# A change to a kernel

A Trainium2 kernel in Tile. Each change is traced through the code before it is run; then its result is given, and at the end why.

## The inputs

From the reference program:

~~~python
D_MODEL = 1024
BATCH = 1
SEQ = 256
DEPTH = 2
N_HEADS = 8
N_KV_HEADS = 2
HEAD_DIM = 64
Q_PER_KV = N_HEADS // N_KV_HEADS
ATTN_WIDTH = N_HEADS * HEAD_DIM
KV_WIDTH = N_KV_HEADS * HEAD_DIM
N_BRANCH = 3
CMP_LEN = 32
CMP_STRIDE = 16
CMP_HIDDEN = 128
SEL_LEN = 64
SEL_TOPK = 16
N_LOCAL_SEL = 2
WINDOW = 512
Q_BLOCK = 64
CONV_WIDTH = D_MODEL // 2
CONV_KERNEL = 31
MIX_WIDTH = ATTN_WIDTH + CONV_WIDTH
IN_WIDTH = ATTN_WIDTH + 6 * KV_WIDTH + N_HEADS * N_BRANCH + 2 * CONV_WIDTH
ROPE_THETA = 500000.0
ROPE_DIM = HEAD_DIM // 4
D_FF = 7 * D_MODEL // 2
N_EXPERTS = 8
TOP_K = 2
MOE_BLOCK = 128
EPS = 1e-6
MEM_LEN = 256
MLA_HEADS = 6
MLA_NOPE = 64
MLA_ROPE = 32
MLA_V = 64
MLA_Q_RANK = 256
MLA_KV_RANK = 128
ROPE_THETA_2 = 10000.0
DIFF_HEADS = 6
DIFF_HD = 32
MOBA_HEADS = 4
MOBA_HD = 64
MOBA_BLOCK = 256
MOBA_TOPK = 3
MOBA_Q_CHUNK = 32
Q_BLOCK_2 = 128
CROSS_HEADS = 4
CROSS_HD = D_MODEL // CROSS_HEADS
D_FF_2 = 4 * D_MODEL
NEG = -1e30
N_ALIBI = DIFF_HEADS + MOBA_HEADS
def setup_inputs(seed=0):
    out = dict(first_inputs(seed))
    for name, value in second_inputs(seed + 1).items():
        if name != "x":
            out[name + "_2"] = value
    return out
def setup_inputs(seed=0):
    import zlib
    import numpy as np
    out = dict(_drawn_inputs(seed))
    spreads = {}
    factors = {'q_norm_g': 4.873,
     'k_norm_g': 3.84,
     'cmp_pos_k': 6.464,
     'attn_norm_2': 4.487,
     'mla_q_norm_2': 8.0,
     'mla_kv_norm_2': 8.0,
     'diff_lambda_q1_2': 5.278,
     'diff_lambda_k1_2': 8.0,
     'diff_sub_norm_2': 7.083,
     'cross_norm_2': 8.0,
     'mem_norm_2': 8.0,
     'mlp_norm_2': 2.89,
     'final_norm_2': 2.845}
    for name, (base, spread) in spreads.items():
        noise = np.random.default_rng([zlib.crc32(name.encode()), seed]).standard_normal(out[name].shape)
        drawn = base * np.exp(spread * noise) if base else spread * noise
        out[name] = jnp.asarray(drawn.astype(out[name].dtype))
    for name, factor in factors.items():
        out[name] = (out[name] * factor).astype(out[name].dtype)
    return out
~~~

## The kernel

This version passes the check below. Parts that the changes do not touch are left out, as marked.

~~~python
import math
from collections import deque
from contextlib import ExitStack, nullcontext
import numpy as np
import concourse.bass as bass
import concourse.tile as tile
from concourse import mybir
from concourse._compat import with_exitstack
from concourse.masks import make_identity
import concourse._compat as _compat
def _warn_once_fixed(msg, *args, **kwargs):
    pass
# ... lines 13 to 18 left out
FT = mybir.dt.float32
FR = mybir.dt.float32r
I32 = mybir.dt.int32
AF = mybir.ActivationFunctionType
OP = mybir.AluOpType
AX = mybir.AxisListType
PSUM = bass.MemoryType.PSUM
S = 256
D = 1024
HD = 64
NCMP = 15
# ... lines 30 to 60 left out
        self.n, self.hi, self.lo, self.raw = n, hi, lo, raw
class Stream:
    RAW, SPL, LAG = 4, 5, 1
# ... lines 64 to 86 left out
    def load(self):
        while self.nd < len(self.todo) and self.live < self.RAW:
            name, c = self.todo[self.nd]
            u, w = self.spec(name)
            t = self.pool.tile([128, 2048], FT, name="raw", tag="raw", bufs=self.RAW)
# ... lines 92 to 101 left out
    def pump(self, lag=None):
# ... lines 103 to 106 left out
        while self.nu < len(self.order) and self.nu < self.nf + self.SPL - lag:
            name, i, raw = self.order[self.nu]
# ... lines 109 to 112 left out
            if raw:
# ... lines 114 to 116 left out
            src = self.chunks[key][:, (i % u) * w:(i % u + 1) * w]
            hi = self.pool.tile([128, 1024], FR, name="whi", tag="whi", bufs=self.SPL)
            lo = self.pool.tile([128, 1024], FR, name="wlo", tag="wlo", bufs=self.SPL)
            self.nc.scalar.activation(hi[:, :w], src, AF.Copy)
# ... lines 121 to 123 left out
            eng.tensor_tensor(lo[:, :w], src, hi[:, :w].bitcast(FT), op=OP.subtract)
            self.split[self.nu] = Unit(self.nu, hi, lo, None)
            self.nu += 1
            self.ended(key)
    def take(self, name, i, raw=False):
        if self.recording:
            self.order.append((name, i, raw))
            return Unit(0, Any_(), Any_(), Any_())
        assert self.order[self.nt] == (name, i, raw), (self.order[self.nt], name, i)
        self.pump(1)
        if self.nu <= self.nt:
            self.pump(0)
        assert self.nu > self.nt, (name, i)
        x = self.split.pop(self.nt)
        x.key = name, i // self.spec(name)[0]
        self.nt += 1
        return x
    def free(self, x):
        if self.recording:
            return
        assert x.n == self.nf
        self.nf += 1
        if x.raw is not None:
            self.ended(x.key)
        self.pump()
class Kernel:
    def __init__(self, ctx, tc, nc, a, order):
        self.tc, self.nc, self.a = tc, nc, a
        self.mock = order is None
        self.big = ctx.enter_context(tc.tile_pool(name="big", bufs=1))
        self.st = Stream(nc, self.big, a, order)
# ... lines 155 to 166 stand in the diff
    def fill(self, n, after):
        todo = [self.fq.popleft() for i in range(min(n, len(self.fq)))]
        with nullcontext() if self.mock else self.tc.issue_after(after.ins):
            for f in todo:
                f()
    def consts(self, ctx):
        nc, a = self.nc, self.a
        c = ctx.enter_context(self.tc.tile_pool(name="consts", bufs=1))
        self.c = c
        self.x = [c.tile([128, D], FT, name=f"x{t}") for t in range(2)]
        for t in range(2):
            nc.sync.dma_start(self.x[t], a["x"][t * 128:(t + 1) * 128])
        self.load_gain()
        self.st.pump()
        self.ident = c.tile([128, 128], FT, name="ident")
        if not self.mock:
            make_identity(nc, self.ident)
        self.mexp = c.tile([128, 24], FT, name="mexp")
        nc.vector.memset(self.mexp, -0.5)
    def consts2(self):
# ... lines 187 to 189 left out
        nc.gpsimd.affine_select(self.cm[:, 128:], self.cm[:, 128:], pattern=[[-1, 128]],
                                compare_op=OP.is_ge, fill=BIG, base=0, channel_multiplier=1)
        self.mc = c.tile([128, 2, NCMP], FT, name="mc")
        nc.gpsimd.memset(self.mc, 0.0)
        for t in range(2):
            nc.gpsimd.affine_select(self.mc[:, t], self.mc[:, t], pattern=[[-16, NCMP]],
                                    compare_op=OP.is_ge, fill=BIG, base=128 * t - 31,
# ... lines 197 to 199 left out
        nc.gpsimd.affine_select(self.rv[:, 0:1], self.rv[:, 0:1], pattern=[[0, 1]],
                                compare_op=OP.is_ge, fill=0.0, base=-31, channel_multiplier=1)
        self.before = c.tile([128, 128], FT, name="before")
        nc.gpsimd.memset(self.before, 1.0)
        nc.gpsimd.affine_select(self.before, self.before, pattern=[[1, 128]],
                                compare_op=OP.is_gt, fill=0.0, base=0, channel_multiplier=-1)
        self.ones = c.tile([128, 128], FT, name="ones")
        nc.gpsimd.memset(self.ones, 1.0)
        self.slot = c.tile([128, 128], FT, name="slot")
        nc.gpsimd.iota(self.slot, pattern=[[1, 128]], base=0, channel_multiplier=0,
                       allow_small_or_imprecise_dtypes=True)
# ... lines 211 to 216 left out
    def column(self, name, srcs):
# ... lines 218 to 220 left out
        for t, (src, n) in enumerate(srcs):
            nc.scalar.dma_start(ti[:n, t:t + 1], src)
            nc.vector.tensor_copy(tf[:n, t:t + 1], ti[:n, t:t + 1])
        return tf
    def rope_table(self, name, pos, P, half, theta):
# ... lines 226 to 261 left out
            g = self.big.tile([128, D], FT, name="gB", tag="gB", bufs=1)
# ... lines 263 to 273 left out
    def rstd(self, ss, n, inv, name="rs"):
        nc = self.nc
        ms = self.small([128, 24], name + "m")
        rs = self.small([128, 24], name)
# ... lines 278 to 282 left out
    def norm_rows(self, xt, g, ahead=None):
        nc = self.nc
        ss = self.small([128, 2], "nss")
        ms = self.small([128, 1], "nrm")
        r = self.small([128, 1], "nr")
        xn = self.big.tile([128, D], FT, name="xn", tag="xn", bufs=2)
        hs = [slice(h * 512, (h + 1) * 512) for h in range(2)]
        with self.tc.high_priority(offset=self.AHEAD if ahead is None else ahead):
# ... lines 291 to 297 left out
    def pair(self, pool, shape, name, bufs=1):
        return (pool.tile(shape, FR, name=name + "h", tag=name + "h", bufs=bufs),
                pool.tile(shape, FR, name=name + "l", tag=name + "l", bufs=bufs))
    def split(self, dst, idx, src):
        hi, lo = dst[0][idx], dst[1][idx]
        self.nc.scalar.activation(hi, src, AF.Copy)
        self.nc.vector.tensor_tensor(lo, src, hi.bitcast(FT), op=OP.subtract)
    def transposed(self, xn, hT, t, ahead=None):
        nc = self.nc
        with self.tc.high_priority(offset=self.AHEAD if ahead is None else ahead):
            for h in range(2):
                p = self.ps("tr")
# ... lines 310 to 314 left out
    def norm(self, xs, gname, tag="hT"):
        g = self.gain(gname)
        hT = self.pair(self.big, [128, 8, S], tag)
        for t in range(2):
            xn = self.norm_rows(xs[t], g)
            self.transposed(xn, hT, t)
        self.load_gain()
        return hT
    def mm3(self, out, L, R, start, stop):
        mm = self.nc.tensor.matmul
        mm(out, L[0], R[0], start=start, stop=False)
        mm(out, L[0], R[1], start=False, stop=False)
        mm(out, L[1], R[0], start=False, stop=stop)
    def ws(self, out, name, i, hT):
        u = self.st.take(name, i)
        for k in range(8):
            sl = slice(k * 128, (k + 1) * 128)
            W = (u.hi[:, sl], u.lo[:, sl])
            self.mm3(out, W, (hT[0][:, k], hT[1][:, k]), k == 0, k == 7)
        self.st.free(u)
    def wm(self, outs, name, i0, hT, n, kper, kn=8):
        for i in range(kn // kper):
            u = self.st.take(name, i0 + i)
            for kc in range(kper):
                k = i * kper + kc
                sl = slice(kc * n, (kc + 1) * n)
                for t, o in enumerate(outs):
                    tk = slice(t * 128, (t + 1) * 128)
                    self.mm3(o, (hT[0][:, k, tk], hT[1][:, k, tk]), (u.hi[:, sl], u.lo[:, sl]),
                             k == 0, k == kn - 1)
            self.st.free(u)
    def out_proj(self, name, mT):
        for h in range(2):
            o = [self.ps("acc") for t in range(2)]
            self.wm(o, name, 4 * h, mT, 512, 2)
            for t in range(2):
                xs = self.x[t][:, h * 512:(h + 1) * 512]
                self.nc.vector.tensor_tensor(xs, o[t], xs, op=OP.add)
    def rope(self, view, tab, n, half, P=128):
        nc = self.nc
        cs, sn = tab
        m1 = self.small([128, 192], "rm1", 2)
        m2 = self.small([128, 192], "rm2", 2)
        m1, m2 = (m[:P, :n * 2 * half].rearrange("p (n d) -> p n d", n=n) for m in (m1, m2))
        nc.vector.tensor_tensor(m1, view, cs[:P, None, :].to_broadcast([P, n, 2 * half]), op=OP.mult)
        nc.vector.tensor_tensor(m2[:, :, :half], view[:, :, half:], sn[:P, None, :half].to_broadcast([P, n, half]), op=OP.mult)
        nc.vector.tensor_tensor(m2[:, :, half:], view[:, :, :half], sn[:P, None, half:].to_broadcast([P, n, half]), op=OP.mult)
        nc.vector.tensor_tensor(view, m1, m2, op=OP.add)
    def mixer1(self, l):
        nc, a = self.nc, self.a
        L = str(l)
        with ExitStack() as cx:
            w = cx.enter_context(self.tc.tile_pool(name="mix" + L, bufs=1, reuse_waits="tile"))
            gt = w.tile([128, 768], FT, name="gt")
            nc.scalar.dma_start(gt, self.row("gqk" + L, 768))
            gcm = w.tile([128, 128], FT, name="gcm")
            nc.scalar.dma_start(gcm, self.row("gcm" + L, 128))
            cw = w.tile([128, 4, 31], FT, name="cw")
            nc.scalar.dma_start(cw, a["conv_w" + L])
            cv = w.tile([128, 12], FT, name="cv")
            nc.scalar.dma_start(cv, a["conv_v" + L])
            cpos = w.tile([128, 2, 16], FT, name="cpos")
            nc.scalar.dma_start(cpos, a["cmp_pos" + L])
            w2 = w.tile([128, 2, HD], FT, name="w2")
            nc.scalar.dma_start(w2, a["cmp_w2" + L])
            hT = self.norm(self.x, "an" + L)
            if l == 0:
                self.consts2()
# ... lines 383 to 413 stand in the diff
                    nc.tensor.transpose(p[:, j * 128:(j + 1) * 128], qk[:, 2 * j:2 * j + 2].rearrange("p h d -> p (h d)"), self.ident)
                nc.scalar.activation(qT[t], p.rearrange("p (j q) -> p j q", j=4), AF.Copy)
# ... lines 416 to 447 stand in the diff
            kcT = w.tile([128, NCMP], FT, name="kcT")
            vc = w.tile([128, 128], FT, name="vc")
            for kv in range(2):
                c2 = w.tile([128, 2, S], FT, name="c2", tag="t2", bufs=3)
                for g in range(2):
                    src = pc[g * HD:(g + 1) * HD, kv * S:(kv + 1) * S]
                    nc.scalar.activation(c2[:HD, g], src, AF.Copy)
                    nc.scalar.activation(c2[HD:, g, :S - 1], src[:, 1:], AF.Copy)
                B = w.tile([128, 16, 2, NCMP], FT, name="B", bufs=1)
                if self.mock:
                    src = Any_()
                else:
                    v = c2[:, :, :]
                    src = bass.AP(tensor=v.tensor, offset=v.offset, ap=[v.ap[0], [2, 16], [S, 2], [16, NCMP]])
                for g in range(2):
# ... lines 463 to 476 stand in the diff
                    nc.vector.tensor_copy(vc[:NCMP], p[:NCMP, :128])
                    continue
                sq = self.small([128, 2, HD], "csq", 1)
                nc.scalar.activation(sq[:NCMP], p[:NCMP, :128].rearrange("p (g d) -> p g d", g=2), AF.Square)
                ss = self.small([128, 2], "css", 1)
                nc.vector.tensor_reduce(ss[:NCMP], sq[:NCMP], axis=AX.X, op=OP.add)
                rs = self.rstd(ss[:NCMP], (NCMP, 2), 1.0 / HD, "cr")
                kc = self.small([128, 2, HD], "kc", 1)
                nc.vector.tensor_tensor(kc[:NCMP], p[:NCMP, :128].rearrange("p (g d) -> p g d", g=2),
# ... lines 486 to 492 stand in the diff
            mT = self.pair(self.big, [128, 8, S], "hT")
# ... lines 494 to 499 stand in the diff
                self.grain("sc", 2)
            self.conv_end(w, acc, cv, mT)
            self.wo_half("wo" + L, o, mT, 1)
            self.add(o)
    def wo_half(self, name, o, mT, part):
        for h in range(2):
            for i in range(2 * part, 2 * part + 2):
                u = self.st.take(name, 4 * part + 2 * h + i - 2 * part)
                for kc in range(2):
                    k = 2 * i + kc
                    sl = slice(kc * 512, (kc + 1) * 512)
                    for t in range(2):
                        tk = slice(t * 128, (t + 1) * 128)
                        self.mm3(o[t][h], (mT[0][:, k, tk], mT[1][:, k, tk]), (u.hi[:, sl], u.lo[:, sl]), k == 0, k == 7)
                self.st.free(u)
    def attend1(self, w, t, qT, kT, V, gates):
        nc = self.nc
        nk = 128 * (t + 1)
        gv = gates[:, t].rearrange("p (h b) -> p h b", b=3)
        po = self.ps("o")
        for g in range(2):
            nm = self.small([128, 4, 2], "nm")
# ... lines 522 to 528 stand in the diff
                for b in range(2):
                    mark = nc.vector.tensor_tensor_reduce(P[:, b, :nk], p[:, b * nk:(b + 1) * nk], self.cm[:, 256 - nk:], 1.0, 3e38,
                                                          OP.add, OP.min, nm[:, j, b:b + 1])
                self.fill(self.F1, mark)
                for b in range(2):
                    nc.scalar.activation(P[:, b, :nk], P[:, b, :nk], AF.Exp, bias=nm[:, j, b:b + 1], scale=-1.0,
                                         accum_out=sm[:, j, b:b + 1])
# ... lines 536 to 545 stand in the diff
                for kc in range(t + 1):
                    p = self.ps("tr")
                    for j in range(4):
                        nc.tensor.transpose(p[:, j * 128:(j + 1) * 128], Ps[j][:, b, kc * 128:(kc + 1) * 128], self.ident)
                    T = w.tile([128, 512], FT, name="PT", bufs=4)
                    nc.scalar.activation(T, p, AF.Copy)
                    nc.tensor.matmul(po[g * HD:(g + 1) * HD], V[:, kc, b, g * HD:(g + 1) * HD], T, start=first, stop=False)
                    first = False
        return po
    def attend_cmp(self, w, t, qT, kcT, vc, gates, po, mT):
        nc = self.nc
        sc = w.tile([128, 2, 4, NCMP], FT, name="sc", bufs=2)
        for g in range(2):
            p = self.ps("tr")
            for j in range(4):
                nc.tensor.matmul(p[:, j * 16:j * 16 + NCMP], qT[g * HD:(g + 1) * HD, j], kcT[g * HD:(g + 1) * HD], start=True, stop=True)
            nc.vector.tensor_tensor(sc[:, g], p[:, :64].rearrange("p (j n) -> p j n", j=4)[:, :, :NCMP],
                                    self.mc[:, t, None, :].to_broadcast([128, 4, NCMP]), op=OP.add)
        s8 = sc.rearrange("p g j n -> p (g j) n")
        m = self.small([128, 8], "cm8")
        nc.vector.tensor_reduce(m, s8, axis=AX.X, op=OP.min)
        nc.vector.tensor_tensor(s8, m[:, :, None].to_broadcast([128, 8, NCMP]), s8, op=OP.subtract)
        nc.scalar.activation(s8, s8, AF.Exp)
        dn = self.small([128, 8], "cd8")
        nc.vector.tensor_reduce(dn, s8, axis=AX.X, op=OP.add)
        nc.vector.tensor_scalar(dn, dn, TINY, None, op0=OP.max)
        nc.vector.reciprocal(dn, dn)
        gv = gates[:, t].rearrange("p (h b) -> p h b", b=3)
        nc.vector.scalar_tensor_tensor(dn, dn, self.rv[:, t:t + 1], gv[:, :, 0], op0=OP.mult, op1=OP.mult)
        mark = nc.vector.tensor_tensor(s8, s8, dn[:, :, None].to_broadcast([128, 8, NCMP]), op=OP.mult)
        for g in range(2):
            p = self.ps("tr")
            for j in range(4):
                nc.tensor.transpose(p[:NCMP, j * 128:(j + 1) * 128], sc[:, g, j], self.ident)
            T = w.tile([128, 512], FT, name="PTc", tag="t2", bufs=3)
            nc.scalar.activation(T[:NCMP], p[:NCMP], AF.Copy)
            nc.tensor.matmul(po[g * HD:(g + 1) * HD], vc[:NCMP, g * HD:(g + 1) * HD], T[:NCMP], start=False, stop=True)
        self.split(mT, (slice(None), slice(0, 4), slice(t * 128, (t + 1) * 128)), po.rearrange("p (j q) -> p j q", j=4))
        return mark
    def conv_end(self, w, acc, cv, mT):
        nc = self.nc
        pb = [self.ps("sc") for j in range(2)]
        pt = [pb[j // 2][:, (j % 2) * S:(j % 2 + 1) * S] for j in range(4)]
        for t in range(2):
            p = self.ps("tr")
            for j in range(4):
                nc.tensor.transpose(p[:, j * 128:(j + 1) * 128], acc[:, j, t * 128:(t + 1) * 128], self.ident)
            st = self.small([128, 6], "bst")
            nc.vector.bn_stats(st, p)
            mv = self.small([128, 2], "bmv")
            nc.vector.bn_aggr(mv, st)
            rs = self.rstd(mv[:, 1:2], (None, 1), 1.0, "lr")
            y = w.tile([128, 512], FT, name="ly", tag="t2", bufs=3)
            nc.vector.tensor_scalar(y, p, mv[:, 0:1], rs, op0=OP.subtract, op1=OP.mult)
            for j in range(4):
                nc.tensor.transpose(pt[j][:, t * 128:(t + 1) * 128], y[:, j * 128:(j + 1) * 128], self.ident)
        for j in range(4):
            y = self.small([128, S], "sg", 2)
            nc.scalar.activation(y, pt[j], AF.Silu, scale=cv[:, 4 + j:5 + j], bias=cv[:, 8 + j:9 + j])
            self.split(mT, (slice(None), 4 + j), y)
    def ffn(self, l):
        nc = self.nc
        hT = self.norm(self.x, f"fn{l}")
        self.grain("sc")
        with ExitStack() as cx:
            w = cx.enter_context(self.tc.tile_pool(name=f"ffn{l}", bufs=1, reuse_waits="tile"))
            y = [[self.ps(("acc", "o")[t]) for h in range(2)] for t in range(2)]
# ... lines 613 to 615 left out
                p = self.ps(("sc", "tr")[f % 2])
# ... lines 617 to 632 left out
    def down(self, y, name, f, A, nf):
        u = self.st.take(name, f)
        for t in range(2):
            sl = slice(t * 128, (t + 1) * 128)
# ... lines 637 to 640 left out
    def add(self, y):
# ... lines 642 to 645 left out
    def mlp(self, l):
        nc = self.nc
        hT = self.norm(self.x, f"ml{l}")
# ... lines 649 to 652 left out
            y = [[self.ps(("acc", "o")[t]) for h in range(2)] for t in range(2)]
# ... lines 654 to 656 left out
                p = self.ps(("sc", "tr")[f2 % 2])
# ... lines 658 to 675 left out
    def moe(self):
        nc = self.nc
        a = self.a
        with ExitStack() as cx:
# ... lines 680 to 683 left out
            R = self.pair(self.big, [128, 8, S], "hT")
            R = [r.rearrange("p (t k) q -> p t (k q)", t=2) for r in R]
            pl = self.ps("acc")
            for t in range(2):
                xn = self.norm_rows(self.x[t], g)
                self.split(R, (slice(None), t), xn)
                for h in range(2):
                    p = self.ps("tr")
# ... lines 692 to 737 left out
            pr = self.ps("acc")
# ... lines 739 to 751 left out
            def gather(e):
                Sx = w.tile([128, 2, 128], FR, name="S", bufs=2)
# ... lines 754 to 759 left out
                    p = self.ps("tr")
# ... lines 761 to 767 left out
                p = self.ps("tr")
                ST = w.tile([128, 2, 128], FR, name="ST", bufs=2)
# ... lines 770 to 774 left out
                sg = self.small([128, 1], "sgate", 2)
                nc.vector.tensor_copy(sg, p[:, 256:257])
                state[e] = hg, ST, sg
            def expert(e, nxt):
                hg, ST, sg = state[e]
# ... lines 780 to 782 left out
                    o = [self.ps(("sc", "acc")[i]) for i in range(2)]
# ... lines 784 to 797 left out
                    p = self.ps("tr")
# ... lines 799 to 838 left out
                        p = self.ps("tr")
# ... lines 840 to 846 left out
    def more_slots(self, w, e, R, rk, gate):
# ... lines 848 to 850 left out
        Sx = w.tile([128, 2, 128], FR, name="S", bufs=2)
# ... lines 852 to 857 left out
            p = self.ps("tr")
# ... lines 859 to 864 left out
        p = self.ps("tr")
        ST = w.tile([128, 2, 128], FT, name="STo")
# ... lines 867 to 871 left out
        sg = self.small([128, 1], "sgo", 1)
        nc.vector.tensor_copy(sg, p[:, 256:257])
        y = [self.ps("acc") for h in range(2)]
        for c in range(7):
            o = [self.ps("sc") for i in range(2)]
# ... lines 877 to 887 left out
            p = self.ps("tr")
# ... lines 889 to 892 left out
            for c2 in range(2):
                W = self.big.tile([128, 2048], FT, name="Wo", tag="eTh", bufs=1)
                nc.sync.dma_start(W, a["md"][(e * 7 + c) * 2 + c2])
                for kc in range(2):
                    k = 2 * c2 + kc
                    f = 4 * c + k
                    for h in range(2):
                        nc.tensor.matmul(y[h], A[:, k * 128:(k + 1) * 128], W[:, kc * D + h * 512:kc * D + (h + 1) * 512],
                                         start=f == 0, stop=f == 27)
        Y = w.tile([128, 2, 512], FT, name="Yo")
        for h in range(2):
            nc.scalar.activation(Y[:, h], y[h], AF.Copy, scale=sg)
        for t in range(2):
            for h in range(2):
                p = self.ps("tr")
                nc.tensor.matmul(p, ST[:, t], Y[:, h], start=True, stop=True)
                xs = self.x[t][:, h * 512:(h + 1) * 512]
                nc.vector.tensor_tensor(xs, p, xs, op=OP.add)
    def alibi(self, pool):
        nc = self.nc
        pr = self.big.tile([128, 2 * S], FT, name="posr", tag="xn", bufs=2)[:, :S]
# ... lines 914 to 916 left out
        dist = self.big.tile([128, 2, S], FT, name="dist", tag="xn", bufs=2)
# ... lines 918 to 921 left out
        for h in range(10):
            x = pool.tile([128, 384], FT, name=f"al{h}", tag=f"al{h}")
            nc.vector.scalar_tensor_tensor(x[:, :128], dist[:, 0, :128], SLOPES[h], self.cm[:, 128:], op0=OP.mult, op1=OP.add)
            nc.vector.scalar_tensor_tensor(x[:, 128:], dist[:, 1], SLOPES[h], self.cm, op0=OP.mult, op1=OP.add)
            self.tab.append((x[:, :128], x[:, 128:]))
    def softmax(self, w, p, tab, nk, i, nm, sm):
        nc = self.nc
        P = w.tile([128, S], FT, name="P", bufs=6)
        nc.vector.tensor_tensor_reduce(P[:, :nk], p[:, :nk], tab, 1.0, 3e38, OP.add, OP.min, nm[:, i:i + 1])
        nc.scalar.activation(P[:, :nk], P[:, :nk], AF.Exp, bias=nm[:, i:i + 1], scale=-1.0, accum_out=sm[:, i:i + 1])
        return P
    def mixer2(self, l, pool):
        nc, a = self.nc, self.a
        L = str(l)
        lam_init = 0.8 - 0.6 * math.exp(-0.3 * l)
        with ExitStack() as cx:
            w = cx.enter_context(self.tc.tile_pool(name="mixb" + L, bufs=1, reuse_waits="tile"))
            gq = w.tile([128, 384], FT, name="gq")
            nc.scalar.dma_start(gq, self.row("mla_g" + L, 384))
            sub = w.tile([128, 384], FT, name="sub")
            nc.scalar.dma_start(sub, self.row("sub" + L, 384))
            lm = w.tile([128, 2, 2, 32], FT, name="lm")
            nc.scalar.dma_start(lm.rearrange("p a b c -> p (a b c)"), self.row("lam" + L, 128))
            hT = self.norm(self.x, "an2" + L)
            if l == 0:
                self.alibi(pool)
            else:
                self.grain("acc")
            nc.vector.tensor_scalar(sub, sub, 1.0 - lam_init, None, op0=OP.mult)
            le = self.small([128, 2], "le", 1)
            lt = self.small([128, 32], "lt", 1)
            for i in range(2):
                nc.vector.scalar_tensor_tensor(lt, lm[:, i, 0], 1.0, lm[:, i, 1], op0=OP.mult, op1=OP.mult, accum_out=le[:, i:i + 1])
            nc.scalar.activation(le, le, AF.Exp)
            nlam = self.small([128, 1], "nlam", 1)
# ... lines 957 to 963 stand in the diff
            cT = self.pair(w, [128, 3, S], "cT")
            kr = w.tile([128, 2, 32], FT, name="kr")
            for t in range(2):
                cn = w.tile([128, 384], FT, name="cn", tag="qa", bufs=1)
                ss = self.small([128, 2], "lss")
                nc.scalar.activation(cn[:, :256], pa[t][:, :256], AF.Square, accum_out=ss[:, 0:1])
                nc.scalar.activation(cn[:, 256:], pa[t][:, 256:384], AF.Square, accum_out=ss[:, 1:2])
                nc.vector.tensor_scalar(ss[:, 1:2], ss[:, 1:2], 2.0, None, op0=OP.mult)
                rs = self.rstd(ss, (None, 2), 1.0 / 256, "lr2")
                nc.vector.scalar_tensor_tensor(cn[:, :256], pa[t][:, :256], rs[:, 0:1], gq[:, :256], op0=OP.mult, op1=OP.mult)
                nc.vector.scalar_tensor_tensor(cn[:, 256:], pa[t][:, 256:384], rs[:, 1:2], gq[:, 256:], op0=OP.mult, op1=OP.mult)
                nc.vector.tensor_copy(kr[:, t], pa[t][:, 384:416])
                p = self.ps("tr")
                for k in range(3):
                    nc.tensor.transpose(p[:, k * 128:(k + 1) * 128], cn[:, k * 128:(k + 1) * 128], self.ident)
                self.split(cT, (slice(None), slice(None), slice(t * 128, (t + 1) * 128)), p[:, :384].rearrange("p (k q) -> p k q", k=3))
                self.rope(kr[:, t:t + 1], self.rope2[t], 1, 16)
            dT = w.tile([128, 10, S], FT, name="dT")
            for i in range(5):
                p = self.ps("acc")
                self.ws(p[:, :S], "d" + L, 2 * i, hT)
                self.ws(p[:, S:], "d" + L, 2 * i + 1, hT)
                for h in range(2):
                    b = 2 * i + h
                    sc = -(32 ** -0.5) if b < 3 else -(HD ** -0.5) if 6 <= b < 8 else 1.0
                    nc.scalar.activation(dT[:, b], p[:, h * S:(h + 1) * S], AF.Copy, scale=sc)
            V = w.tile([128, 2, 640], FT, name="V")
            pv = [self.ps("acc") for t in range(2)]
            self.wm([p[:, :384] for p in pv], "dv" + L, 0, hT, 384, 2)
            for t in range(2):
                nc.scalar.activation(V[:, t, :384], pv[t][:, :384], AF.Copy)
            pv = self.ps("acc")
            pw = self.ps("acc")
            self.wm([pv[:, :256], pw[:, :256]], "mv" + L, 0, hT, 256, 4)
            for t, p in enumerate((pv, pw)):
                nc.vector.tensor_copy(V[:, t, 384:], p[:, :256])
# ... lines 1000 to 1002 left out
            pq = [[self.ps(("acc", "o")[t]) for h in range(2)] for t in range(2)]
            for h in range(2):
                u = self.st.take("uq" + L, h)
                for k in range(2):
                    sl = slice(k * 288, (k + 1) * 288)
                    for t in range(2):
                        tk = slice(t * 128, (t + 1) * 128)
                        self.mm3(pq[t][h][:, :288], (cT[0][:, k, tk], cT[1][:, k, tk]), (u.hi[:, sl], u.lo[:, sl]), k == 0, k == 1)
                self.st.free(u)
            for t in range(2):
                qa = w.tile([128, 6, 96], FT, name="qa", bufs=1)
                for h in range(2):
                    nc.scalar.activation(qa[:, 3 * h:3 * h + 3], pq[t][h][:, :288].rearrange("p (h d) -> p h d", d=96), AF.Copy, scale=-(96 ** -0.5))
                self.rope(qa[:, :, 64:], self.rope2[t], 6, 16)
                self.heads_T(qa, qaT, t)
            pk = [[self.ps(("acc", "o")[t]) for h in range(2)] for t in range(2)]
            u = self.st.take("ukv" + L, 0)
            for h in range(2):
                sl = slice(h * 384, (h + 1) * 384)
                for t in range(2):
                    tk = slice(t * 128, (t + 1) * 128)
                    self.mm3(pk[t][h][:, :384], (cT[0][:, 2, tk], cT[1][:, 2, tk]), (u.hi[:, sl], u.lo[:, sl]), True, True)
            self.st.free(u)
# ... lines 1026 to 1040 left out
            p = self.ps("tr")
# ... lines 1042 to 1048 left out
    def attend2(self, w, t, dT, V, qaT, kaT, va, nlam, sub, mT):
        nc = self.nc
        nk = 128 * (t + 1)
        tk = slice(t * 128, (t + 1) * 128)
        def transposed(P):
            p = self.ps("tr")
# ... lines 1055 to 1061 left out
        for g0 in range(0, 10, 2):
            nm = self.small([128, 2], "nm2")
            sm = self.small([128, 2], "sm2")
            Ps = []
            for i, (kind, h) in enumerate(jobs[g0:g0 + 2]):
                p = self.ps("sc")
# ... lines 1068 to 1086 left out
        for h in range(6):
            nm = self.small([128, 2], "nm2")
            sm = self.small([128, 2], "sm2")
            Ps = []
            for i in range(2):
                r = slice((h % 2) * 64 + i * 32, (h % 2) * 64 + i * 32 + 32)
                p = self.ps("sc")
                nc.tensor.matmul(p[:, :nk], dT[r, h // 2, tk], dT[r, 3 + h // 2, :nk], start=True, stop=True)
                Ps.append(self.softmax(w, p, self.tab[h][t], nk, i, nm, sm))
            nc.vector.reciprocal(sm, sm)
            nc.vector.tensor_tensor(sm[:, 1:2], sm[:, 1:2], nlam, op=OP.mult)
            nc.vector.tensor_scalar(Ps[1][:, :nk], Ps[1][:, :nk], sm[:, 1:2], None, op0=OP.mult)
            nc.vector.scalar_tensor_tensor(Ps[0][:, :nk], Ps[0][:, :nk], sm[:, 0:1], Ps[1][:, :nk], op0=OP.mult, op1=OP.add)
            T = transposed(Ps[0])
            for kc in range(t + 1):
                nc.tensor.matmul(po[:, h * 64:(h + 1) * 64], T[:, kc * 128:(kc + 1) * 128], V[:, kc, h * 64:(h + 1) * 64], start=kc == 0, stop=kc == t)
        o = w.tile([128, 6, 64], FT, name="od", tag="qa", bufs=1)
        nc.scalar.activation(o.rearrange("p h d -> p (h d)"), po[:, :384], AF.Square)
        ss = self.small([128, 6], "dss")
        nc.vector.tensor_reduce(ss, o, axis=AX.X, op=OP.add)
        rs = self.rstd(ss, (None, 6), 1.0 / 64, "dr")
        nc.vector.tensor_tensor(o, po[:, :384].rearrange("p (h d) -> p h d", d=64), rs[:, :, None].to_broadcast([128, 6, 64]), op=OP.mult)
        of = o.rearrange("p h d -> p (h d)")
        nc.vector.tensor_tensor(of, of, sub, op=OP.mult)
        p = self.ps("tr")
        for k in range(3):
            nc.tensor.transpose(p[:, k * 128:(k + 1) * 128], of[:, k * 128:(k + 1) * 128], self.ident)
        self.split(mT, (slice(None), slice(3, 6), tk), p[:, :384].rearrange("p (k q) -> p k q", k=3))
    def cross(self, l):
        nc, a = self.nc, self.a
        L = str(l)
        with ExitStack() as cx:
            w = cx.enter_context(self.tc.tile_pool(name="cross" + L, bufs=1, reuse_waits="tile"))
            hT = self.norm(self.x, "cr" + L)
            self.grain("sc")
            kT = w.tile([128, 8, S], FT, name="kT")
            nc.sync.dma_start(kT, self.mk[l])
            V = w.tile([128, 2, D], FT, name="V")
            nc.sync.dma_start(V, self.mv[l])
            qT = w.tile([128, 8, S], FT, name="qT")
            for i in range(4):
                p = self.ps("acc")
                self.ws(p[:, :S], "xq" + L, 2 * i, hT)
                self.ws(p[:, S:], "xq" + L, 2 * i + 1, hT)
                nc.scalar.activation(qT[:, 2 * i:2 * i + 2], p.rearrange("p (b q) -> p b q", b=2), AF.Copy, scale=-1.0 / 16)
            mT = self.pair(self.big, [128, 8, S], "hT")
            PT = [w.tile([128, 2, S], FT, name="PT", bufs=4) for h in range(4)]
            for t in range(2):
                tk = slice(t * 128, (t + 1) * 128)
                for h in range(4):
                    p = self.ps("sc")
                    for k in range(2):
                        nc.tensor.matmul(p[:, :S], qT[:, 2 * h + k, tk], kT[:, 2 * h + k], start=k == 0, stop=k == 1)
                    nm = self.small([128, 1], "xnm")
                    sm = self.small([128, 1], "xsm")
                    nc.vector.tensor_reduce(nm, p[:, :S], axis=AX.X, op=OP.min)
                    P = w.tile([128, S], FT, name="P", bufs=3)
                    nc.scalar.activation(P, p[:, :S], AF.Exp, bias=nm, scale=-1.0, accum_out=sm)
                    nc.vector.reciprocal(sm, sm)
                    nc.vector.tensor_scalar(P, P, sm, None, op0=OP.mult)
                    p = self.ps("tr")
                    for m in range(2):
                        nc.tensor.transpose(p[:, m * 128:(m + 1) * 128], P[:, m * 128:(m + 1) * 128], self.ident)
                    nc.vector.tensor_copy(PT[h][:, :, tk], p[:, :S].rearrange("p (m q) -> p m q", m=2))
            for h in range(4):
                p = self.ps("sc")
                for c in range(2):
                    for m in range(2):
                        nc.tensor.matmul(p[:, c * S:(c + 1) * S], V[:, m, h * 256 + c * 128:h * 256 + (c + 1) * 128], PT[h][:, m],
# ... lines 1156 to 1168 stand in the diff
    def grain(self, tag, n=1):
        nc, eT = self.nc, self.eT
        for _ in range(n):
            l, i = self.grains.popleft()
            L = str(l)
            p = self.ps(tag)
            if i < 4:
                self.ws(p[:, :S], "xk" + L, 2 * i, eT)
                self.ws(p[:, S:], "xk" + L, 2 * i + 1, eT)
                dst = self.mk[l][:, 2 * i:2 * i + 2]
            else:
                c = i - 4
                us = [self.st.take("xv" + L, 2 * c + i) for i in range(2)]
                for t in range(2):
                    tk = slice(t * 128, (t + 1) * 128)
                    for k in range(8):
                        u, sl = us[k // 4], slice(k % 4 * S, (k % 4 + 1) * S)
                        self.mm3(p[:, t * S:(t + 1) * S], (eT[0][:, k, tk], eT[1][:, k, tk]), (u.hi[:, sl], u.lo[:, sl]), k == 0, k == 7)
                for u in us:
                    self.st.free(u)
                dst = self.mv[l][:, :, c * S:(c + 1) * S]
            o = self.big.tile([128, 2, S], FT, name="mo", tag="mo", bufs=1)
            nc.scalar.activation(o, p.rearrange("p (b q) -> p b q", b=2), AF.Copy)
            nc.scalar.dma_start(dst, o)
    def run(self, ctx):
        nc = self.nc
        dr = ctx.enter_context(self.tc.tile_pool(name="scratch", bufs=1, space=bass.MemoryType.DRAM))
        self.mk = [dr.tile([128, 8, S], FT, name=f"mk{l}") for l in range(2)]
        self.mv = [dr.tile([128, 2, D], FT, name=f"mv{l}") for l in range(2)]
# ... lines 1198 to 1202 left out
        with ExitStack() as cx:
# ... lines 1204 to 1209 left out
            for t in range(2):
                xn = self.norm_rows(self.x[t], g)
                nc.sync.dma_start(self.a["out"][t * 128:(t + 1) * 128], xn)
# ... lines 1213 to 1216 left out
def order_of_weights():
    k = Kernel(Any_(), Any_(), Any_(), Any_(), None)
    k.run(Any_())
    return k.st.order
# ... lines 1221 to 1242 left out
        L = str(l)
# ... lines 1244 to 1316 left out
~~~

## The check

Each version is built for the chip and then run in the instruction-level simulator with its race detector on. The run must end, and the outputs must be finite and agree with the reference within bounds. A version can fail by a data race, a semaphore race, a deadlock, NaN or inf, wrong values, a read of memory that it has not written, or a refusal by the build. The simulator fills memory that was never written with NaN and refuses most reads of bytes that still belong to an earlier tile. Tile gives a tile its slot at its first write; tiles of one tag take their slots in the order in which the code first writes them, while other ready work may be reordered; a deadlock over slots is found when the kernel is built.

## Change 1, to the kernel above

~~~diff
--- before.py
+++ after.py
@@ -155,12 +155,16 @@
         self.psp = ctx.enter_context(tc.tile_pool(name="psum", bufs=8, space=PSUM))
         self.sm = ctx.enter_context(tc.tile_pool(name="small", bufs=4))
         self.fq = deque()
+        self.trs = deque(["t0", "t1"])
         self.gains = deque(["an0", "fn0", "an1", "fn1", "an20", "cr0", "ml0", "an21", "cr1", "ml1", "fin"])
         self.gload = deque()
     AHEAD = 100
     F0, F1, F2 = 30, 2, 4
-    PS = {"acc": 2, "o": 2, "sc": 2, "tr": 2}
+    PS = {"acc": 2, "o": 2, "sc": 2, "t0": 1, "t1": 1}
     def ps(self, tag):
+        if tag == "tr":
+            tag = self.trs[0]
+            self.trs.rotate(-1)
         return self.psp.tile([128, 512], FT, name=tag, tag=tag, bufs=self.PS[tag])
     def small(self, shape, name, bufs=3):
         return self.sm.tile(shape, FT, name=name, tag=name, bufs=bufs)
@@ -383,31 +387,53 @@
             else:
                 self.grain("acc")
             nc.vector.tensor_scalar(gt[:, :512], gt[:, :512], -0.125, None, op0=OP.mult)
+            hp = w.tile([128, 4, 30 + S], FT, name="hp")
+            acc = w.tile([128, 4, S], FT, name="acc")
+            nc.gpsimd.memset(hp[:, :, :30], 0.0)
+            def conv_in(j):
+                p = self.ps("acc")
+                self.ws(p[:, :S], "u" + L, 2 * j, hT)
+                self.ws(p[:, S:], "u" + L, 2 * j + 1, hT)
+                sg = self.small([128, S], "sg", 2)
+                nc.scalar.activation(sg, p[:, S:], AF.Sigmoid)
+                return nc.vector.tensor_tensor(hp[:, j, 30:], p[:, :S], sg, op=OP.mult)
+            def tap(j, k):
+                if k == 0:
+                    nc.vector.tensor_scalar(acc[:, j], hp[:, j, k:k + S], cw[:, j, k:k + 1], cv[:, j:j + 1], op0=OP.mult, op1=OP.add)
+                else:
+                    nc.vector.scalar_tensor_tensor(acc[:, j], hp[:, j, k:k + S], cw[:, j, k:k + 1], acc[:, j], op0=OP.mult, op1=OP.add)
+            for j in range(2):
+                mark = conv_in(j)
+            for jj in (0, 2):
+                for k in range(31):
+                    for j in (jj, jj + 1):
+                        self.fq.append(lambda j=j, k=k: tap(j, k))
+            self.fill(self.F0, mark)
             pa = [self.ps("sc") for t in range(2)]
             self.wm(pa, "q" + L, 0, hT, 512, 2)
             pb = [self.ps("o") for t in range(2)]
             self.wm(pb, "kv" + L, 0, hT, 512, 2)
-            if l == 0:
-                self.memory(w, 0, ("acc", "hp"))
             qT = [w.tile([128, 4, 128], FT, name=f"qT{t}") for t in range(2)]
             kT = w.tile([128, 2, S], FT, name="kT")
             V = w.tile([128, 2, 2, 128], FT, name="V")
             for t in range(2):
                 qk = w.tile([128, 12, HD], FT, name="qk", bufs=2)
-                sq = qk.rearrange("p h d -> p (h d)")
-                nc.scalar.activation(sq[:, :512], pa[t], AF.Square)
-                nc.scalar.activation(sq[:, 512:], pb[t][:, :256], AF.Square)
+                qf = qk.rearrange("p h d -> p (h d)")
+                ss = self.small([128, 12], "qss")
+                for src, h0, n in ((pa[t], 0, 8), (pb[t], 8, 4)):
+                    sq = w.tile([128, 8, HD], FT, name="sq", tag="P", bufs=6)
+                    nc.scalar.activation(sq[:, :n], src[:, :n * HD].rearrange("p (h d) -> p h d", d=HD), AF.Square)
+                    so, si = ss[:, h0:h0 + n], sq[:, :n]
+                    if n == 8:
+                        so, si = so.rearrange("p (j g) -> p g j", g=2), si.rearrange("p (g j) d -> p g j d", g=2)
+                    nc.vector.tensor_reduce(so, si, axis=AX.X, op=OP.add)
                 nc.scalar.activation(V[:, t], pb[t][:, 256:].rearrange("p (b d) -> p b d", b=2), AF.Copy)
-                ss = self.small([128, 12], "qss")
-                nc.vector.tensor_reduce(ss, sq.rearrange("p (h d) -> p h d", d=HD), axis=AX.X, op=OP.add)
                 rs = self.rstd(ss, (None, 12), 1.0 / HD, "qr")
                 nc.vector.tensor_tensor(qk[:, :8].rearrange("p (j g) d -> p g j d", g=2),
                                         pa[t].rearrange("p (g j d) -> p g j d", g=2, j=4),
-                                        rs[:, :8].rearrange("p (g j) -> p g j", g=2)[:, :, :, None].to_broadcast([128, 2, 4, HD]),
-                                        op=OP.mult)
-                nc.vector.tensor_tensor(qk[:, 8:], pb[t][:, :256].rearrange("p (h d) -> p h d", d=HD),
-                                        rs[:, 8:12, None].to_broadcast([128, 4, HD]), op=OP.mult)
-                nc.vector.tensor_tensor(qk.rearrange("p h d -> p (h d)"), qk.rearrange("p h d -> p (h d)"), gt, op=OP.mult)
+                                        gt[:, :512].rearrange("p (g j d) -> p g j d", g=2, j=4), op=OP.mult)
+                nc.vector.tensor_tensor(qf[:, 512:], pb[t][:, :256], gt[:, 512:], op=OP.mult)
+                nc.vector.tensor_tensor(qk, qk, rs[:, :, None].to_broadcast([128, 12, HD]), op=OP.mult)
                 self.rope(qk[:, :, :16], self.rope1[t], 12, 8)
                 p = self.ps("tr")
                 for j in range(4):
@@ -416,32 +442,25 @@
                 p = self.ps("tr")
                 for b in range(2):
                     nc.tensor.transpose(p[:, b * 128:(b + 1) * 128], qk[:, 8 + 2 * b:10 + 2 * b].rearrange("p h d -> p (h d)"), self.ident)
-                nc.vector.tensor_copy(kT[:, :, t * 128:(t + 1) * 128], p[:, :256].rearrange("p (b q) -> p b q", b=2))
-            hp = w.tile([128, 4, 30 + S], FT, name="hp")
-            nc.gpsimd.memset(hp[:, :, :30], 0.0)
-            for j in range(4):
-                p = self.ps("acc")
-                self.ws(p[:, :S], "u" + L, 2 * j, hT)
-                self.ws(p[:, S:], "u" + L, 2 * j + 1, hT)
-                sg = self.small([128, S], "sg", 2)
-                nc.scalar.activation(sg, p[:, S:], AF.Sigmoid)
-                mark = nc.vector.tensor_tensor(hp[:, j, 30:], p[:, :S], sg, op=OP.mult)
-            acc = w.tile([128, 4, S], FT, name="acc")
-            def tap(j, k):
-                if k == 0:
-                    nc.vector.tensor_scalar(acc[:, j], hp[:, j, k:k + S], cw[:, j, k:k + 1], cv[:, j:j + 1], op0=OP.mult, op1=OP.add)
-                else:
-                    nc.vector.scalar_tensor_tensor(acc[:, j], hp[:, j, k:k + S], cw[:, j, k:k + 1], acc[:, j], op0=OP.mult, op1=OP.add)
-            for jj in (0, 2):
-                for k in range(31):
-                    for j in (jj, jj + 1):
-                        self.fq.append(lambda j=j, k=k: tap(j, k))
-            self.fill(self.F0, mark)
-            pg = [self.ps("acc") for t in range(2)]
-            self.wm([p[:, :24] for p in pg], "gt" + L, 0, hT, 24, 8)
+                nc.scalar.activation(kT[:, :, t * 128:(t + 1) * 128], p[:, :256].rearrange("p (b q) -> p b q", b=2), AF.Copy)
+            if l == 0:
+                self.memory(w, 0, "gm")
+            for j in range(2, 4):
+                mark = conv_in(j)
+            self.trs = deque(["t0", "acc"])
+            u = self.st.take("gt" + L, 0)
+            p = self.ps("t1")
+            for k in range(8):
+                sl = slice(k * 24, (k + 1) * 24)
+                self.mm3(p[:24, :S], (u.hi[:, sl], u.lo[:, sl]), (hT[0][:, k], hT[1][:, k]), k == 0, k == 7)
+            self.st.free(u)
+            gs = w.tile([128, S], FT, name="gs", tag="t2", bufs=3)
+            nc.scalar.activation(gs[:24], p[:24, :S], AF.Sigmoid)
+            p = self.ps("t1")
             gates = w.tile([128, 2, 24], FT, name="gates")
             for t in range(2):
-                nc.scalar.activation(gates[:, t], pg[t][:, :24], AF.Sigmoid)
+                nc.tensor.transpose(p[:, t * 24:(t + 1) * 24], gs[:24, t * 128:(t + 1) * 128], self.ident[:24, :24])
+            nc.scalar.activation(gates, p[:, :48].rearrange("p (t g) -> p t g", t=2), AF.Copy)
             pc = self.ps("acc")
             self.ws(pc[:, :S], "c" + L, 0, hT)
             self.ws(pc[:, S:], "c" + L, 1, hT)
@@ -463,14 +482,18 @@
                     nc.vector.tensor_tensor(B[:, :, g], src[:, :, g],
                                             cpos[:, kv, :, None].to_broadcast([128, 16, NCMP]), op=OP.add)
                 u = self.st.take(("w1k" if kv == 0 else "w1v") + L, 0, raw=True)
-                p = self.ps("tr")
+                p = self.ps("t1")
                 for i in range(16):
-                    nc.tensor.matmul(p[:, :30], u.raw[:, i * 128:(i + 1) * 128], B[:, i].rearrange("p g n -> p (g n)"),
+                    nc.tensor.matmul(p[:30, :128], B[:, i].rearrange("p g n -> p (g n)"), u.raw[:, i * 128:(i + 1) * 128],
                                      start=i == 0, stop=i == 15)
                 self.st.free(u)
+                hr = w.tile([128, 128], FT, name="hr")
+                nc.scalar.activation(hr[:30], p[:30, :128], AF.Gelu_apprx_tanh)
+                p = self.ps("t1")
+                nc.tensor.transpose(p[:, :30], hr[:30], self.ident[:30, :30])
                 hid = w.tile([128, 30], FT, name="hid", bufs=2)
-                nc.scalar.activation(hid, p[:, :30], AF.Gelu_apprx_tanh)
-                p = self.ps("tr")
+                nc.scalar.activation(hid, p[:, :30], AF.Copy)
+                p = self.ps("t1")
                 for g in range(2):
                     nc.tensor.matmul(p[:NCMP, g * HD:(g + 1) * HD], hid[:, g * NCMP:(g + 1) * NCMP], w2[:, kv], start=True, stop=True)
                 if kv:
@@ -486,7 +509,7 @@
                                         rs[:, :, None].to_broadcast([NCMP, 2, HD]), op=OP.mult)
                 nc.vector.tensor_tensor(kc[:NCMP].rearrange("p g d -> p (g d)"), kc[:NCMP].rearrange("p g d -> p (g d)"), gcm[:NCMP], op=OP.mult)
                 self.rope(kc[:NCMP, :, :16], self.ropec, 2, 8, NCMP)
-                p = self.ps("tr")
+                p = self.ps("t1")
                 nc.tensor.transpose(p[:, :NCMP], kc[:NCMP].rearrange("p g d -> p (g d)"), self.ident[:NCMP, :NCMP])
                 nc.vector.tensor_copy(kcT, p[:, :NCMP])
             po = [self.attend1(w, t, qT[t], kT, V, gates) for t in range(2)]
@@ -494,6 +517,7 @@
             for t in range(2):
                 mark = self.attend_cmp(w, t, qT[t], kcT, vc, gates, po[t], mT)
             self.fill(200, mark)
+            self.trs = deque(["t0", "t1"])
             o = [[self.ps(("acc", "o")[t]) for h in range(2)] for t in range(2)]
             self.wo_half("wo" + L, o, mT, 0)
             if l == 0:
@@ -522,7 +546,7 @@
             sm = self.small([128, 4, 2], "smx")
             Ps = []
             for j in range(4):
-                p = self.ps(("sc", "acc")[j % 2])
+                p = self.ps("sc")
                 nc.tensor.matmul(p[:, :2 * nk].rearrange("p (b k) -> p b k", b=2), qT[g * HD:(g + 1) * HD, j],
                                  kT[g * HD:(g + 1) * HD, :, :nk], start=True, stop=True)
                 P = w.tile([128, 2, S], FT, name="P", bufs=6)
@@ -536,10 +560,10 @@
                 Ps.append(P)
             nc.vector.tensor_scalar(sm, sm, TINY, None, op0=OP.max)
             nc.vector.reciprocal(sm, sm)
-            nc.vector.tensor_tensor(sm, sm, gv[:, 4 * g:4 * g + 4, 1:3], op=OP.mult)
+            mark = nc.vector.tensor_tensor(sm, sm, gv[:, 4 * g:4 * g + 4, 1:3], op=OP.mult)
             for j in range(4):
                 for b in range(2):
-                    mark = nc.vector.tensor_scalar(Ps[j][:, b, :nk], Ps[j][:, b, :nk], sm[:, j, b:b + 1], None, op0=OP.mult)
+                    nc.scalar.activation(Ps[j][:, b, :nk], Ps[j][:, b, :nk], AF.Copy, scale=sm[:, j, b:b + 1])
             self.fill(self.F2, mark)
             first = True
             for b in range(2):
@@ -957,7 +981,7 @@
             nc.vector.tensor_tensor(nlam, le[:, 1:2], le[:, 0:1], op=OP.subtract)
             nc.vector.tensor_scalar(nlam, nlam, lam_init, None, op0=OP.subtract)
             if l == 0:
-                self.memory(w, 1, ("dT", "V"))
+                self.memory(w, 1, "dT")
             self.grain("acc", 2)
             pa = [self.ps("acc") for t in range(2)]
             self.wm([p[:, :416] for p in pa], "a" + L, 0, hT, 416, 2)
@@ -1156,13 +1180,13 @@
                                          start=m == 0, stop=m == 1)
                 self.split(mT, (slice(None), slice(2 * h, 2 * h + 2)), p.rearrange("p (c q) -> p c q", c=2))
             self.out_proj("xo" + L, mT)
-    def memory(self, w, l, tags):
-        nc = self.nc
-        g = w.tile([128, D], FT, name="gm", tag=tags[0])
+    def memory(self, w, l, tag):
+        nc = self.nc
+        g = w.tile([128, D], FT, name="gm", tag=tag)
         nc.scalar.dma_start(g, self.row("me" + str(l), D))
         self.eT = self.pair(self.big, [128, 8, S], "eT")
         for t in range(2):
-            m = w.tile([128, D], FT, name="mem", tag=tags[1])
+            m = self.big.tile([128, D], FT, name="mem", tag="xn", bufs=2)
             nc.scalar.dma_start(m, self.a["mem"][t * 128:(t + 1) * 128])
             self.transposed(self.norm_rows(m, g, 0), self.eT, t, 0)
         self.grains = deque([(l, i) for i in range(8)])
~~~

### Trace

1. Hunks in order.
   - `__init__`/`ps`: the PSUM tag "tr" (2 slots) becomes "t0" and "t1" (1 each). The deque `trs` rotates at each `ps("tr")`.
   - mixer1 front: `hp`, `acc`, `conv_in`, `tap` and `fill(F0)` move before the q/kv products. Only j=0,1 of the convolution run first.
   - qk norm: squares go to `sq` (tag "P"), `ss` is stored permuted, the gain is applied before `rs`.
   - kT copy moves to ScalarE. `memory` moves after the t loop and conv_in(2), conv_in(3) follow it.
   - Gates: computed as [24, 256], then transposed through "t1". `trs` becomes t0/acc.
   - Compression MLP: operands swapped, with new `hr` and a transpose; its PSUM tag is "t1".
   - After the last attend_cmp, `trs` returns to t0/t1.
   - attend1: scores use "sc" only; P is scaled on ScalarE; `mark` moves to the `sm` multiply.
   - `memory`: gain tag "gm" or "dT"; `mem` comes from `big`, tag "xn".

2. Banks. acc 2 + o 2 + sc 2 + t0 1 + t1 1 = 8 tiles of 512 fp32, 2 KiB each. The Trainium skill's PSUM page gives 8 banks of 2 KiB, so this fits exactly. No printed line indexes `PS["tr"]`: every "tr" passes through `ps`, which rewrites the tag first, also for `("sc", "tr")[f % 2]`.

3. Does alternating single slots create a cycle that two shared slots did not? It would need one "tr" tile held while two later ones are used. In the t loop, the q transpose takes t0 and is copied to `qT`, and the k transpose takes t1 and is copied to `kT`; the next trip reuses them after those copies. conv_end takes one per t, and its long-lived outputs `pt` are in "sc". attend1 copies each p to T at once, and cross copies to `PT` at once. Some moe and ffn bodies are left out, so their holds cannot be traced. The printed lines show no long hold.

4. Long holds in mixer1. `conv_in(0)`, `conv_in(1)` use acc and finish with the multiply into `hp`. `pa` holds both sc, `pb` both o. During the t loop only t0 and t1 are needed. `memory` uses t0/t1 by `transposed`. conv_in(2), (3) use acc again. Then `pc` takes one acc until the kv=1 copies to c2. The kv loop takes only "t1". Are attend1's "tr" tiles able to block it? They are t0 and acc; each acc tile is copied out by ScalarE into one of four PT slots and needs nothing held by `pc`. acc first writes come in the order conv, pc, transposes, and `pc` needs only weights and hT. No cycle.

5. "t1" chain. Gate p: 24 matmuls, then `activation(gs[:24]...)` releases it. Second t1: two transposes, then the copy to `gates`. kv=0: 16 matmuls → `hr` → t1 transpose → `hid` → t1 product → `sq` and `kc` read it → t1 for `kcT`. For its slot, each next first write waits only for the readers of the previous one. Closed.

6. `trs` at other boundaries. With t0/acc in force, would `o`, which takes both acc slots and both o slots, block conv_end's transposes? `self.trs = deque(["t0", "t1"])` stands before `o` is made, so conv_end's transposes do not compete with `o` for the acc slots. Layer 1 starts with t0/t1. Closed by that line.

7. Filler taps. The queue is 62 taps for j=0,1, then 62 for j=2,3. F0 pops 30, that is k=0..14 of j=0,1, whose `hp` rows exist. attend1 pops 4·2+4 = 12 per (t, g), 48 in total, reaching entry 78, thus j=2,3. By then conv_in(2), (3) have been traced, since both precede attend1 in the code. `fill(200)` pops the remaining 46, before conv_end reads `acc`. Each `mark` is a VectorE instruction, as the taps are. The new `mark` in attend1 depends on `gates`, which depends on no later tap. The taps of one j remain a chain through `acc[:, j]` in order.

8. qk values. `pa` heads are (g j). `so[(j g)]`, seen as g,j, receives the sum of `si[g, j]`, so `ss` is in (j g) order, that of `qk`. For g=1, j=2: source head 6, destination 5, and `rs[:, 5]` scales qk head 5. Correct. The gain previously met qk in (j g) order and now meets it in (g j) order: gt head 6 in place of head 5. Does it differ? Only if q gains differ per head. The host packing of "gqk" is left out; a q_norm gain named apart from heads over HEAD_DIM would be repeated per head, and no printed line shows otherwise. The k part `gt[:, 512:]` keeps its order. Multiplying gain before rs only alters rounding. Each VectorE op has at most one PSUM tensor.

9. `sq` slots. [128, 8, 64] fp32 is 2048 bytes, as P [128, 2, 256]. Four uses finish at the reduce. For n=4, only `sq[:, :4]` is written and read.

10. Gates. lhsT is `u.hi[:, sl]` [128, 24], moving is hT [128, 256], so out is [24, 256] = p[:24, :S]. Is the flag pattern sound? mm3 starts at k=0 and stops at k=7 in one group. The transpose takes gs[:24, 128 columns] with a 24×24 identity to [128, 24] at column t·24; columns 0..47 are all written before the copy. `gs` shares "t2" (3 slots, 2048 bytes), reading 1024. Partition starts are 0.

11. Compression. lhsT = B[:, i] [128, 30] contiguous, rhs = raw [128, 128]: p[:30, :128] is the transpose of the old product. Gelu on rows, then transpose with ident[:30, :30] to [128, 30] gives the former `hid`. Both operands are fp32. `hr` rows 0..29 only are written and read.

12. ScalarE scaling: `AF.Copy, scale=sm[:, j, b:b + 1]` uses a [128, 1] pointer, a form the Trainium skill's ScalarE page allows. The transposes read P afterwards, with the dependency tracked by tile.

13. `memory` on "xn", 2 slots: first writes m0, xn0, m1, xn1. m1 waits for the readers of m0, which are in norm_rows(m0); xn1 waits for the transposes of xn0. No tile waits on itself. In mixer2, posr and dist of `alibi` precede and are fully read by the end of the table lines. "gm" no longer shares `acc` or `hp`, which are live here. In mixer2 "dT" serves g before `dT` is written, and g's readers are earlier.

14. hT: the later `mT` reuses the tag only after attend1 in code; conv_in, gt and c readers all precede its first write. Weight order is recorded by the mock run through the same code, so `take` matches; the moved "u" calls stay in ascending order.

15. Space. mix0 gains gm 4096 + hr 512 = 4608 bytes per partition. Printed mix0 tiles come to about 63 KB. Mixer2 with its ten 1536-byte alibi tiles (15360) plus dT 10240, V 5120, cT 6144, P and others not fully shown comes to a similar or larger figure, and it did not grow. The complete sum cannot be formed because tile lines are left out.

16. Weighing. No certain fault appears. Residual risks are the gain order of step 8, the space of step 15, and left-out holders of "tr". The riskiest new access is the use of acc for attention transposes beside `pc`, closed by the reset of `trs` before `o` and by immediate copies. The forecast is a pass.

Verdict before the run: it passes the check (chance of passing: 88 in 100).

### Result

The version passed the check.

## Why change 1 passed

A near version deadlocked:

~~~text
DeadlockException: Deadlock detected!
Tile mem_737 (needed by I-738, InstDMACopy from kernel.py::1188) is waiting for a slot of tag 'hp' of pool 'mix0' (bufs=1); all of that tag's slots are held by hp_372.
Tile gB_1920 (needed by I-1921, InstDMACopy from kernel.py::267) is waiting for a slot of tag 'gB' (without tag= or offset=, a tile's tag is its name) of pool 'big' (bufs=1); all of that tag's slots are held by gB_179.
Tile gm_733 (needed by I-734, InstDMACopy from kernel.py::1184) is waiting for a slot of tag 'acc' of pool 'mix0' (bufs=1); all of that tag's slots are held by acc_373.
[cut]
~~~

From that version to this one (the hunks that bear on the fault; 2 others are left out):

~~~diff
--- before.py
+++ after.py
@@ -443,5 +445,5 @@
                 nc.scalar.activation(kT[:, :, t * 128:(t + 1) * 128], p[:, :256].rearrange("p (b q) -> p b q", b=2), AF.Copy)
             if l == 0:
-                self.memory(w, 0, ("acc", "hp"))
+                self.memory(w, 0, "gm")
             for j in range(2, 4):
                 mark = conv_in(j)
@@ -1179,11 +1181,11 @@
                 self.split(mT, (slice(None), slice(2 * h, 2 * h + 2)), p.rearrange("p (c q) -> p c q", c=2))
             self.out_proj("xo" + L, mT)
-    def memory(self, w, l, tags):
-        nc = self.nc
-        g = w.tile([128, D], FT, name="gm", tag=tags[0], bufs=2 if tags[0] == tags[1] else 1)
+    def memory(self, w, l, tag):
+        nc = self.nc
+        g = w.tile([128, D], FT, name="gm", tag=tag)
         nc.scalar.dma_start(g, self.row("me" + str(l), D))
         self.eT = self.pair(self.big, [128, 8, S], "eT")
         for t in range(2):
-            m = w.tile([128, D], FT, name="mem", tag=tags[1], bufs=2 if tags[0] == tags[1] else 1)
+            m = self.big.tile([128, D], FT, name="mem", tag="xn", bufs=2)
             nc.scalar.dma_start(m, self.a["mem"][t * 128:(t + 1) * 128])
             self.transposed(self.norm_rows(m, g, 0), self.eT, t, 0)
~~~

The change makes `hp` and `acc` live much earlier: both are written by `conv_in` and the first filled taps before `self.memory(w, 0, "gm")` is reached, and `acc` is read as late as `conv_end`. So the easiest break is scratch for `memory` that borrows their tags. The version holds because `g` has its own tag "gm" and `mem` takes one of two "xn" slots in `big`, freed by the reads in `norm_rows` and `transposed`.

The near version called `self.memory(w, 0, ("acc", "hp"))` at the same point. Its message names this: `gm_733` waits for 'acc' held by `acc_373`, `mem_737` for 'hp' held by `hp_372`. Likely closing path: `acc` is released only after `conv_end`'s transposes of it, whose "tr" tiles follow, in the order of first writes, those of `transposed` in `memory`, and these need `gm` and `mem`. The `gB_1920` wait is likely a knock-on; the message is cut.

In the original kernel the same tags were safe because `memory` stood before `hp` and `acc` were first written. The deciding rule, from the task's account of Tile and the message: a tile of a one-slot tag waits until every access of the holder is done.

On a chip. No chip run of this version is shown, and a pass in the simulator leaves that open.

The trace in hindsight. The forecast was right. Step 13 decided it: "gm" no longer shares `acc` or `hp`, "which are live here", and the "xn" order is m0, xn0, m1, xn1 over two slots. Recounted: 8 banks; 30 + 48 = 78 taps out of 124, leaving 46; 4096 + 512 = 4608 bytes. Step 16 named acc sharing with `pc` as riskiest; the near run points to step 13's place instead. The pass settles the gain-order doubt of step 8 for these inputs, the space doubt of step 15 and the unseen "tr" holders of step 3. Those steps rested on left-out lines, as did step 13's claim that posr and dist are fully read.

To carry over. When a change moves the first write of a tile ahead of a helper that borrows that tile's one-slot tag, check whether any access of the tile depends on the helper, for example by its result, by the order in which tiles of one tag take their slots or by `issue_after`; if so, give the helper another tag or slot, place it before that first write, or remove that dependency.
